# A change to a kernel

A Trainium2 kernel in Tile. Each change is traced through the code before it is run; then its result is given, and at the end why.

## The inputs

From the reference program:

~~~python
D_MODEL = 1024
BATCH = 1
SEQ = 512
DEPTH = 2
MIX_WIDTH = D_MODEL
GDN_WIDTH = MIX_WIDTH // 2
GDN_HEAD_DIM = 128
GDN_HEADS = GDN_WIDTH // GDN_HEAD_DIM
CONV_K = 4
CHUNK = 64
S5_WIDTH = MIX_WIDTH - GDN_WIDTH
S5_GROUP = 16
S5_GROUPS = S5_WIDTH // S5_GROUP
S5_STATE = 64
D_FF = ((8 * D_MODEL // 3 + 127) // 128) * 128
N_MOD = 9
PROJ_WIDTH = 4 * GDN_WIDTH + 2 * GDN_HEADS + S5_WIDTH
EPS = 1e-6
kernel_name = "hybrid_gdn_s5_macaron_block"
~~~

The reference program's inputs, by name, type and shape:

~~~text
x: float32 [1, 512, 1024]
c: float32 [1, 1024]
w_mod: float32 [2, 1024, 9216]
b_mod: float32 [2, 9216]
ff1_norm_pre: float32 [2, 1024]
ff1_norm_post: float32 [2, 1024]
ff1_w_in: float32 [2, 1024, 5632]
ff1_w_out: float32 [2, 2816, 1024]
mix_norm_pre: float32 [2, 1024]
mix_norm_post: float32 [2, 1024]
mix_w_in: float32 [2, 1024, 2568]
conv_w: float32 [2, 4, 1536]
a_log: float32 [2, 4]
dt_bias: float32 [2, 4]
gdn_norm_w: float32 [2, 128]
s5_a_re: float32 [2, 32, 64]
s5_a_im: float32 [2, 32, 64]
s5_log_dt: float32 [2, 32]
s5_b_re: float32 [2, 32, 64, 16]
s5_b_im: float32 [2, 32, 64, 16]
s5_c_re: float32 [2, 32, 16, 64]
s5_c_im: float32 [2, 32, 16, 64]
s5_d: float32 [2, 32, 16]
s5_w_glu: float32 [2, 512, 512]
mix_w_out: float32 [2, 1024, 1024]
ff2_norm_pre: float32 [2, 1024]
ff2_norm_post: float32 [2, 1024]
ff2_w_in: float32 [2, 1024, 5632]
ff2_w_out: float32 [2, 2816, 1024]
~~~

## The kernel

This version passes the check below. Parts that the changes do not touch are left out, as marked.

~~~python
from contextlib import ExitStack, nullcontext
import concourse.bass as bass
import concourse.tile as tile
from concourse import mybir
from concourse._compat import with_exitstack
F32 = mybir.dt.float32
F32R = mybir.dt.float32r
I32 = mybir.dt.int32
AF = mybir.ActivationFunctionType
ALU = mybir.AluOpType
PSUM = bass.MemoryType.PSUM
DRAM = bass.MemoryType.DRAM
P = 128
T = 512
HT = 256
KD = 8
NF = 22
PASSES = ((0, 7), (7, 14), (14, 22))
UFF = 2 * NF + NF
UMIX = 20 + 2 + 8
ULAYER = 2 * UFF + UMIX
EPS = 1e-6
ROUND = 12582912.0
MASKED = -1048576.0
BASE = 16
NSLOT = 71
NHALF = 3
NSMALL = {1: 12, 2: 16, 4: 16, 8: 13, 16: 6, 128: 11}
V_NORM = 0
V_BMOD = 48
V_CONV = 120
V_GNW = 168
V_DTB = 169
V_ALOG = 185
NVEC = 201
S_ARE, S_AIM, S_LDT = 0, 16, 32
S_BRE, S_BIM, S_CRE, S_CIM, S_D2 = 0, 64, 128, 192, 256
C_ID, C_ONE, C_TRI, C_SUF, C_NEG = 0, 128, 256, 384, 512
C_BD = 640
C_BS = 672
C_LV = 704
ORDER = "2u3"
C_GM = 736
C_E = C_GM + 2
NCST = C_E + BASE
@with_exitstack
def trunk(ctx: ExitStack, tc: tile.TileContext, x_d, c, wmod, wun, vecs, wab, s5p, cst_d, out, depth=2):
    nc = tc.nc
    PE, ACT, DVE, POOL = nc.tensor, nc.scalar, nc.vector, nc.gpsimd
    const = ctx.enter_context(tc.tile_pool(name="const", bufs=1))
    big = ctx.enter_context(tc.tile_pool(name="big", bufs=1))
    vec_p = ctx.enter_context(tc.tile_pool(name="vec", bufs=2))
    ar_p = ctx.enter_context(tc.tile_pool(name="arena", bufs=NSLOT))
    hf_p = ctx.enter_context(tc.tile_pool(name="half", bufs=NHALF))
    raw_p = ctx.enter_context(tc.tile_pool(name="raw", bufs=4))
    sm_p = ctx.enter_context(tc.tile_pool(name="small", bufs=4))
    pw_p = ctx.enter_context(tc.tile_pool(name="prep", bufs=1))
    ps_mm = ctx.enter_context(tc.tile_pool(name="psmm", bufs=4, space=PSUM))
    ps_bg = ctx.enter_context(tc.tile_pool(name="psbg", bufs=4, space=PSUM))
    dr_p = ctx.enter_context(tc.tile_pool(name="dram", bufs=1, space=DRAM))
    def slot(name, dt=F32):
        return ar_p.tile([P, T], dt, tag="ar", name=name)
    def small(n, name):
        return sm_p.tile([P, n], F32, tag=f"s{n}", name=name, bufs=NSMALL[n])
    def mmps(name):
        return ps_mm.tile([P, T], F32, tag="mm", name=name)
    def bgps(name):
        return ps_bg.tile([P, T], F32, tag="bg", name=name)
    def q4(t):
        return t.rearrange("p (c i) -> p c i", c=4)
    def col(t, n):
        return t.rearrange("p (a b) -> p a b", b=1).to_broadcast([P, t.shape[1], n])
    def rep(t, n):
        return t.rearrange("p (a b) -> p a b", a=1).to_broadcast([P, n, t.shape[1]])
    x = big.tile([P, 4, 1024], F32, name="x")
    scr = big.tile([P, T], F32, name="scr")
    cst = const.tile([P, NCST], F32, name="cst")
    crow = [slot(f"crow{i}") for i in range(2)]
    for i in range(2):
        nc.sync.dma_start(out=crow[i][0:1], in_=c[:, i * T:i * T + T])
    nc.scalar.dma_start(out=cst[:, :2 * P], in_=cst_d[:, :2 * P])
    for tg in range(4):
        nc.sync.dma_start(out=x[:, tg], in_=x_d[:, tg])
    ident = cst[:, C_ID:C_ID + P]
    ones = cst[:, C_ONE:C_ONE + P]
    tri = cst[:, C_TRI:C_TRI + P]
    suf = cst[:, C_SUF:C_SUF + P]
    cb = const.tile([P, 1024], F32, name="cb")
    identr = const.tile([P, P], F32R, name="identr")
    sufr = const.tile([P, P], F32R, name="sufr")
    negr = const.tile([P, P], F32R, name="negr")
    def rest():
        behind(nc.scalar.dma_start(out=cst[:, 2 * P:], in_=cst_d[:, 2 * P:]))
        POOL.tensor_copy(identr, ident)
        POOL.tensor_copy(sufr, suf)
        POOL.tensor_copy(negr, cst[:, C_NEG:C_NEG + P])
    after = {}
    def behind(i):
        if "act" in after:
            order(i, after["act"])
        return i
    def order(i, j):
        tc.add_manual_dep(i.ins, j.ins.name, mybir.DependencyInfo(
            mybir.DependencyClass.NoSync, mybir.DependencyReason.DATA), reason="off the critical path")
    first = {}
    junk = const.tile([P, P], F32, name="junk")
    POOL.memset(junk[:, 0:1], 0.0)
    vec = {}
    mod = {}
    def load_vec(l):
        vec[l] = vec_p.tile([P, NVEC], F32, tag="vec", name=f"vec{l}")
        behind(nc.scalar.dma_start(out=vec[l], in_=vecs[l]))
        mod[l] = vec_p.tile([P, 72], F32, tag="mod", name=f"mod{l}")
    def gen_mod(l, tiles):
        for n in tiles:
            w = raw_p.tile([P, 1024], F32, tag="raw", name=f"wm{l}_{n}")
            nc.sync.dma_start(out=w, in_=wmod[l, n])
            m = small(1, f"ma{l}_{n}")
            DVE.scalar_tensor_tensor(w, w, 1.0, cb, op0=ALU.mult, op1=ALU.mult, accum_out=m)
            DVE.tensor_tensor(mod[l][:, n:n + 1], m, vec[l][:, V_BMOD + n:V_BMOD + n + 1], op=ALU.add)
            yield
    def modvec(l, i):
        return mod[l][:, 8 * i:8 * i + 8]
    def scale_pre(l, s):
        A = vec_p.tile([P, 8], F32, tag="A", name=f"A{l}_{s}")
        DVE.scalar_tensor_tensor(A, modvec(l, 3 * s + 1), 1.0, vec[l][:, V_NORM + 16 * s:V_NORM + 16 * s + 8],
                                 op0=ALU.add, op1=ALU.mult)
        DVE.tensor_scalar(A, A, 32.0, None, op0=ALU.mult)
        return A
    def scale_post(l, s):
        G = vec_p.tile([P, 8], F32, tag="G", name=f"G{l}_{s}")
# ... lines 132 to 135 left out
        gt = pw_p.tile([P, P], F32, tag="gt", name=f"Gt{l}_{s}")
        DVE.tensor_copy(gt[0:8], ps[0:8, 0:P])
        d = dr_p.tile([1, 1024], F32, tag="grow", name=f"Gd{l}_{s}", bufs=2)
# ... lines 139 to 143 left out
    bg = []
    def prio(n):
        return tc.high_priority(n) if n else nullcontext()
    def traced():
        return nc.cur_bb.bb.instructions
    def pin(start, engines):
        last = {}
        for i in traced()[start:]:
            if i.engine in engines:
                if i.engine in last:
                    tc.add_manual_dep(i, last[i.engine].name, mybir.DependencyInfo(
                        mybir.DependencyClass.NoSync, mybir.DependencyReason.DATA), reason="program order")
                last[i.engine] = i
    def spread(units, **gens):
        bg.extend([g, n / units, 0.0] for g, n in gens.values())
    def tick():
        for e in list(bg):
            e[2] += e[1]
            while e[2] >= 1:
                e[2] -= 1
                if next(e[0], bg) is bg:
                    bg.remove(e)
                    break
    def drain():
        while bg:
            for e in list(bg):
                if next(e[0], bg) is bg:
                    bg.remove(e)
    class Weights:
        def __init__(self):
            self.i = self.p = 0
            self.q = {}
            self.late = []
        def load(self):
            l, n = divmod(self.p, ULAYER)
            raw = raw_p.tile([P, 1024], F32, tag="raw", name=f"w{l}_{n}")
            nc.sync.dma_start(out=raw, in_=wun[l, n])
            self.p += 1
            return raw
        def high(self, raw, nm):
            hi = [slot(f"wh{nm}_{j}", F32R) for j in range(2)]
            for j in range(2):
                ACT.copy(hi[j], raw[:, j * T:j * T + T])
            return hi
        def low(self, raw, hi, nm):
            lo = [slot(f"wl{nm}_{j}", F32R) for j in range(2)]
            for j in range(2):
                n = nm % ULAYER - UFF
                e = POOL if 16 <= n < 26 else DVE
                e.tensor_tensor(lo[j], raw[:, j * T:j * T + T], hi[j].bitcast(F32), op=ALU.subtract)
            return lo
        def prep(self):
            nm = self.p
            raw = self.load()
            hi = self.high(raw, nm)
            self.q[nm] = (hi, self.low(raw, hi, nm))
        def prefetch(self, n, defer=0):
            for i in range(n):
                if self.p < depth * ULAYER:
                    if i < n - defer:
                        self.prep()
                    else:
                        nm = self.p
                        raw = self.load()
                        self.late.append((raw, self.high(raw, nm), nm))
        def lows(self):
            for raw, hi, nm in self.late:
                self.q[nm] = (hi, self.low(raw, hi, nm))
            self.late.clear()
        def get(self, look):
            self.lows()
            while self.p < min(depth * ULAYER, self.i + 1 + look):
                self.prep()
            self.i += 1
            return self.q.pop(self.i - 1)
    W = Weights()
    def mm3(ps, w, j, h, sl, start, stop):
        hi, lo = [t[j // 4][:, j % 4 * P:j % 4 * P + P] for t in w]
        PE.matmul(ps, hi, h[0][:, sl], start=start, stop=False)
        PE.matmul(ps, hi, h[1][:, sl], start=False, stop=False)
        mark["pe"] = PE.matmul(ps, lo, h[0][:, sl], start=False, stop=stop)
    def mmo(ps, w, g, tg, start, stop):
        hi, lo = w
        gh, gl = [t[:, tg * P:tg * P + P] for t in g]
        PE.matmul(ps, gh, hi, start=start, stop=False)
        PE.matmul(ps, gh, lo, start=False, stop=False)
        mark["pe"] = PE.matmul(ps, gl, hi, start=False, stop=stop)
    def rsqrt(v, name):
        n = v.shape[1]
        y, t = small(n, name + "y"), small(n, name + "t")
        yi = y.bitcast(I32)
        DVE.tensor_scalar(yi, v.bitcast(I32), 1, None, op0=ALU.logical_shift_right)
        DVE.tensor_scalar(yi, yi, -1.0, float(0x5f3759df), op0=ALU.mult, op1=ALU.add)
        DVE.tensor_tensor(t, y, y, op=ALU.mult)
        DVE.tensor_tensor(t, t, v, op=ALU.mult)
        DVE.scalar_tensor_tensor(t, t, -10.0 / 3, t, op0=ALU.add, op1=ALU.mult)
        DVE.scalar_tensor_tensor(y, t, 5.0, y, op0=ALU.add, op1=ALU.mult)
        DVE.tensor_tensor(t, y, y, op=ALU.mult)
        DVE.scalar_tensor_tensor(t, t, -27.0 / 1024, v, op0=ALU.mult, op1=ALU.mult)
        DVE.scalar_tensor_tensor(y, t, 0.5625, y, op0=ALU.add, op1=ALU.mult)
        return y
    HALF = (slice(0, HT), slice(HT, T))
    FULL = slice(0, T)
    def half(name):
        return hf_p.tile([P, HT], F32, tag="hf", name=name)
    def warm(n):
        for _ in range(n):
            PE.matmul(first["spare"], ones, cst[:, :2 * P], start=True, stop=True)
    def new_h(name):
        return [(slot(f"{name}h{k}", F32R), slot(f"{name}l{k}", F32R)) for k in range(KD)]
    class Out:
        def __init__(self, l, s, name, part):
            self.name = name
            self.G = scale_post(l, s)
            self.last = l == depth - 1 and s == 2
            self.part = part
            self.r, self.y = {}, {}
            self.n = {}
            self.next = (l, s + 1) if s < 2 else (l + 1, 0)
            self.h = None
# ... lines 264 to 303 left out
        def norm(self, s, name):
            v = small(1, name + "v")
            DVE.tensor_scalar(v, s[:, 0:1], s[:, 1:2], 1024 * EPS, op0=ALU.add, op1=ALU.add)
            return rsqrt(v, name)
        def turn(self, i, hp, w0, w1):
            start = mark["n"]
            def upto(n):
                while mark["n"] < start + n:
                    yield
# ... lines 313 to 334 left out
        def evac(self, bank, b, i):
            (p0, p1), ks = (bank[:, :HT], bank[:, HT:]), (2 * b, 2 * b + 1)
            (h0, l0), (h1, l1) = [[t[:, HALF[i]] for t in self.h[k]] for k in ks]
            A0, A1 = [self.A[:, k:k + 1] for k in ks]
            s0, s1 = [self.sh[:, k:k + 1] for k in ks]
            t0, t1 = [half(f"{self.name}t{i}{k}") for k in ks]
            DVE.tensor_scalar(t1, p1, A1, s1, op0=ALU.mult, op1=ALU.add)
            ACT.activation(h0, p0, AF.Identity, scale=A0, bias=s0)
            DVE.scalar_tensor_tensor(t0, p0, A0, h0.bitcast(F32), op0=ALU.mult, op1=ALU.subtract)
            ACT.copy(h1, t1)
            DVE.tensor_tensor(l1, t1, h1.bitcast(F32), op=ALU.subtract)
            ACT.activation(l0, t0, AF.Identity, bias=s0)
    side = []
    mark = {"n": 0}
    def step():
        mark["n"] += 1
        while side:
            try:
                next(side[0])
                break
            except StopIteration:
                side.pop(0)
    def flush():
        while side:
            step()
    def finish(o, i):
        if i == 0:
            W.prefetch(6 if o.part else 6, 0 if o.part else 2)
        else:
            W.prefetch(2 if o.part else 2)
        if not o.last:
            if o.part:
                a = ((24,36) if i else (12, 24)) if o.next[1] else ((24,36) if i else (12, 24))
            else:
                a = (16,34) if i else (16, 26)
            side.append(o.turn(i, (200 if i else 400) if o.next[1] == 1 else (200 if i else 400), *a))
# ... lines 371 to 386 left out
        def w(dh, n):
            u, j = divmod(dh * KD + n, 2)
            return [t[j] for t in hold_w[u]]
# ... lines 390 to 412 left out
    KO = (4, 5, 6, 7, 0, 1, 2, 3)
    hold_w = {}
    LOOK = 3
    def ff(l, s, h):
        name = f"f{l}{s}"
        part = {}
        def getw(look=LOOK, ticks=True):
            w = W.get(look)
            if ticks:
                tick()
            return w
        def evac(j, sl, pg, pu, g):
            n = sl.stop - sl.start
            sg = (half if n == HT else slot)(f"{name}sg{j}")
            ACT.activation(sg, pg[:, :n], AF.Silu)
            DVE.tensor_tensor(sg, sg, pu[:, :n], op=ALU.mult)
            after["act"] = ACT.copy(g[0][:, sl], sg)
            DVE.tensor_tensor(g[1][:, sl], sg, g[0].bitcast(F32)[:, sl], op=ALU.subtract)
        g = {}
        def newg(j):
            g[j] = (slot(f"{name}gh{j}", F32R), slot(f"{name}gl{j}", F32R))
# ... lines 434 to 477 left out
                    def unit(kk):
                        u, j = divmod(dh * nk + kk, 2)
                        if u not in hold:
                            hold[u] = getw(ticks=dh == 1)
                        return [t[j] for t in hold[u]]
# ... lines 483 to 495 left out
    def gen_prep(l):
        sp = pw_p.tile([P, 48], F32, tag="sp", name=f"sp{l}")
        behind(nc.sync.dma_start(out=sp, in_=s5p[l, :, 0:48]))
        def tiny(nm):
            return pw_p.tile([P, 16], F32, tag="t" + nm, name=f"t{nm}{l}")
        def mul(o, a, b):
            DVE.tensor_tensor(o, a, b, op=ALU.mult)
        def add(o, a, b):
            DVE.tensor_tensor(o, a, b, op=ALU.add)
        def sub(o, a, b):
            DVE.tensor_tensor(o, a, b, op=ALU.subtract)
        def ts(o, a, s1, s2, o0, o1):
            DVE.tensor_scalar(o, a, s1, s2, op0=o0, op1=o1)
        t1, t2 = tiny("1"), tiny("2")
        def cm(nm, ar, ai, br, bi):
            orr, oi = tiny(nm + "r"), tiny(nm + "i")
            mul(t1, ar, br)
            mul(t2, ai, bi)
            sub(orr, t1, t2)
            mul(t1, ar, bi)
            mul(t2, ai, br)
            add(oi, t1, t2)
            return orr, oi
        aim = sp[:, S_AIM:S_AIM + 16]
        ar, dt, mag, th = tiny("ar"), tiny("dt"), tiny("mag"), tiny("th")
        ACT.activation(dt, sp[:, S_LDT:S_LDT + 16], AF.Exp)
        neg[l] = vec_p.tile([P, 16], F32, tag="neg", name=f"neg{l}")
# ... lines 523 to 530 left out
        DVE.tensor_scalar(kq, kq, ROUND, None, op0=ALU.subtract)
# ... lines 532 to 539 left out
        DVE.scalar_tensor_tensor(s, s, 1.0, r, op0=ALU.add, op1=ALU.mult)
# ... lines 541 to 544 left out
        DVE.tensor_scalar(c2, c2, 1.0, None, op0=ALU.add)
# ... lines 546 to 559 left out
        r4 = vec_p.tile([P, 16], F32, tag="r4", name=f"r4{l}")
# ... lines 561 to 584 left out
        if l == 0:
            s5d["t"] = dr_p.tile([4, P, 7 * T], F32, tag="s5d", name="s5d")
        dram = s5d["t"]
        gm = cst[:, C_GM:C_GM + 2]
        def pmul(o, a, b):
            POOL.tensor_tensor(o, a, b, op=ALU.mult)
# ... lines 591 to 598 left out
        def params(ch):
            t = pw_p.tile([P, 384], F32, tag="bc", name=f"pr{l}{ch}bc")
            behind(nc.sync.dma_start(out=t, in_=s5p[l, :, 48 + 384 * ch:432 + 384 * ch]))
            return t
        def close(ch, nm, w, c, er, ei, c0r, c0n, dd, qg, diag):
# ... lines 604 to 620 left out
            gs = pw_p.tile([P, P], F32, tag="gs", name=nm + "gs")
# ... lines 622 to 635 left out
        for ch in range(4):
            qs = slice(4 * ch, 4 * ch + 4)
            def a2(v):
                return col(v[:, qs], 16)
            def q3(v):
                return v.rearrange("p (q h) -> p q h", h=16)
            def part_h(off):
                return q3(bc[:, off:off + 64])
            def at(v, t):
                return v.rearrange("p (q t h) -> p t q h", q=4, t=4)[:, t]
            def gmask(o, v):
                pmul(o.rearrange("p (q g h) -> p q g h", q=4, g=2),
                     v.rearrange("p q (a h) -> p q a h", a=1).to_broadcast([P, 4, 2, 16]),
                     gm.rearrange("p (a g b) -> p a g b", a=1, b=1).to_broadcast([P, 4, 2, 16]))
            def diag(i, src, ch=ch):
                for g in range(2):
                    v = dram[ch, 64 * g:64 * g + 64, i * T:i * T + T].rearrange("p (q g n) -> p q g n", q=4, g=2)
                    nc.sync.dma_start(out=v[:, :, g], in_=src(g))
            nm = f"pr{l}{ch}"
            h1 = q3(pw_p.tile([P, 64], F32, tag="k1", name=nm + "k1"))
            h2 = q3(pw_p.tile([P, 64], F32, tag="k2", name=nm + "k2"))
            def step(o_r, o_i, i_r, i_i, m_r, m_i):
                pmul(h1, i_r, m_r)
                pmul(h2, i_i, m_i)
                POOL.tensor_tensor(o_r, h1, h2, op=ALU.subtract)
                pmul(h1, i_r, m_i)
                pmul(h2, i_i, m_r)
                POOL.tensor_tensor(o_i, h1, h2, op=ALU.add)
# ... lines 664 to 673 left out
            c0r = pw_p.tile([P, P], F32, tag="c0r", name=nm + "c0r")
            c0n = pw_p.tile([P, P], F32, tag="c0n", name=nm + "c0n")
            cin = q3(pw_p.tile([P, 64], F32, tag="cin", name=nm + "cin"))
# ... lines 677 to 718 left out
        for _ in range(4):
# ... lines 720 to 722 left out
    NPREP = 15 + 4 * 19 + 4
    def gen_s5(l, utc, res, nm0, chunks):
        for ch in chunks:
# ... lines 726 to 728 left out
            def table(i):
                t = slot(nm + f"tb{i}")
                nc.sync.dma_start(out=t, in_=s5d["t"][ch, :, i * T:i * T + T])
                return t
# ... lines 733 to 736 left out
            U = slot(nm + "U")
# ... lines 738 to 742 left out
            for q in range(4):
                PE.matmul(q4(vi)[:, q], q4(mbi)[:, q], q4(U)[:, q], start=True, stop=True)
            t = [slot(nm + f"t{i}") for i in range(4)]
            DVE.tensor_tensor(t[0], er, vr, op=ALU.mult)
# ... lines 747 to 750 left out
            DVE.tensor_tensor(t[0], t[0], t[1], op=ALU.add)
            POOL.tensor_tensor(t[2], t[2], t[3], op=ALU.subtract)
            yield
            wr, wi = t[1], t[3]
            for q in range(4):
                rr = s5r[l][:, 4 * ch + q:4 * ch + q + 1].to_broadcast([P, P])
                DVE.tensor_tensor_scan(q4(wr)[:, q], rr, q4(t[0])[:, q], 0.0, op0=ALU.mult, op1=ALU.add)
            for q in range(4):
                rr = s5r[l][:, 4 * ch + q:4 * ch + q + 1].to_broadcast([P, P])
                DVE.tensor_tensor_scan(q4(wi)[:, q], rr, q4(t[2])[:, q], 0.0, op0=ALU.mult, op1=ALU.add)
            yield
            cr, cn, dm = table(2), table(3), table(4).rearrange("p (t g q h) -> p q g t h", t=4, g=2, q=4)
# ... lines 763 to 765 left out
            DVE.tensor_tensor(g[2], er, wi, op=ALU.mult)
            POOL.tensor_tensor(g[3], ei, wr, op=ALU.mult)
            yield
            sr, si = t[1], t[3]
            POOL.memset(q4(sr)[:, :, 0:1], 0.0)
            POOL.memset(q4(si)[:, :, 0:1], 0.0)
            DVE.tensor_tensor(q4(sr)[:, :, 1:], q4(g[0])[:, :, :P - 1], q4(g[1])[:, :, :P - 1], op=ALU.subtract)
            POOL.tensor_tensor(q4(si)[:, :, 1:], q4(g[2])[:, :, :P - 1], q4(g[3])[:, :, :P - 1], op=ALU.add)
            yield
            py = bgps(nm + "y")
            for q in range(4):
                PE.matmul(q4(py)[:, q], q4(U)[:, q], dm[:, q], start=True, stop=False)
                PE.matmul(q4(py)[:, q], q4(sr)[:, q], q4(cr)[:, q], start=False, stop=False)
                PE.matmul(q4(py)[:, q], q4(si)[:, q], q4(cn)[:, q], start=False, stop=True)
            ytc = slot(nm + "ytc")
            ACT.activation(ytc.rearrange("p (t a h) -> p a t h", t=4, a=8),
# ... lines 782 to 786 left out
            y, yh, yl = slot(nm + "yf"), slot(nm + "yh", F32R), slot(nm + "yl", F32R)
            ACT.copy(y.rearrange("p (c t) -> p t c", t=4), q4(ps))
            ACT.copy(yh, y)
            DVE.tensor_tensor(yl, y, yh.bitcast(F32), op=ALU.subtract)
            res[ch] = (y, yh, yl)
            yield
    def gen_decay(gates, decs, name, wait):
        beta, gh, gr, eg = gates
        trig = {}
        for a, b in ((0, 2), (2, 4)):
            for hd in range(a, b):
                hs = slice(4 * hd, 4 * hd + 4)
                trig[hd] = [slot(f"{name}h{hd}tg{i}", F32R) for i in range(2)]
                for o, i in zip(trig[hd], (gh, gr)):
                    POOL.tensor_tensor(q4(o), rep(tri, 4), col(i[:, hs], P), op=ALU.mult)
            yield
            for hd in range(a, b):
                pg = bgps(f"{name}h{hd}pg")
                PE.matmul(pg, sufr, trig[hd][0], start=True, stop=False)
                PE.matmul(pg, sufr, trig[hd][1], start=False, stop=False)
                PE.matmul(q4(pg), identr, rep(negr, 4), start=False, stop=True)
                dec = decs[hd] = slot(f"{name}h{hd}dec")
                e = ACT.activation(dec, pg, AF.Exp)
            for i in wait:
                order(i, e)
            wait.clear()
        wait.append(None)
    def gen_pair(l, pr, qkv, gates, decs, zs, yk, done, name):
        v = vec[l]
        beta, gh, gr, eg = gates
        hds = (2 * pr, 2 * pr + 1)
        nms = [f"{name}h{hd}" for hd in hds]
        nm = f"{name}g{pr}"
        js = slice(8 * pr, 8 * pr + 8)
        q, k, vv, kt, dec = [[None, None] for _ in range(5)]
        TWO = range(2)
        def e8(t, n):
            return t.rearrange("p (j n) -> p j n", j=8)[:, :, 0:n] if n else t
        def tr(src, n):
            ps = bgps(n)
            for c in range(4):
                PE.transpose(q4(ps)[:, c], q4(src)[:, c], ident)
            return ps
        def mm4(n, a, b):
            ps = bgps(n)
            for c in range(4):
                PE.matmul(q4(ps)[:, c], q4(a)[:, c], q4(b)[:, c], start=True, stop=True)
            return ps
        ss = small(16, nm + "ss")
        for i in TWO:
            while (hds[i], 2) not in qkv:
                yield
            q[i], k[i], vv[i] = [qkv.pop((hds[i], n)) for n in range(3)]
            tk = tr(k[i], nms[i] + "tk")
            for c in range(4):
                ACT.activation(junk, q4(tk)[:, c], AF.Square, accum_out=ss[:, 8 + 4 * i + c:9 + 4 * i + c])
            kt[i] = slot(nms[i] + "kt")
            ACT.copy(kt[i], tk)
            tk = None
            yield
            tq = tr(q[i], nms[i] + "tq")
            for c in range(4):
                ACT.activation(junk, q4(tq)[:, c], AF.Square, accum_out=ss[:, 4 * i + c:4 * i + c + 1])
            tq = None
            yield
        while hds[1] not in decs:
            yield
        dec = [decs.pop(hd) for hd in hds]
        DVE.tensor_scalar(ss, ss, EPS, None, op0=ALU.add)
        s2 = small(8, nm + "s2")
        DVE.reciprocal(s2, ss[:, 8:16])
        DVE.tensor_tensor(s2, s2, beta[:, js], op=ALU.mult)
        yield
        U = [None, None]
        cu, cx = slot(nm + "cu"), slot(nm + "cx")
        ud, xc = [t.rearrange("p (j n) -> p j n", j=8) for t in (cu[:, :HT], cu[:, HT:])]
        xt, pe = [t.rearrange("p (j n) -> p j n", j=8) for t in (cx[:, :HT], cx[:, HT:])]
        for i in TWO:
            pu = mm4(nms[i] + "pu", k[i], k[i])
            U[i] = slot(nms[i] + "U")
            for c in range(4):
                ACT.activation(q4(U[i])[:, c], q4(pu)[:, c], AF.Copy, scale=s2[:, 4 * i + c:4 * i + c + 1])
            pu = None
            DVE.tensor_tensor(U[i], U[i], dec[i], op=ALU.mult)
            for g in range(4):
                gs = slice(32 * g, 32 * g + 32)
                ACT.copy(ud[gs, 4 * i:4 * i + 4], q4(U[i])[gs, :, gs])
        nb = 32 // BASE
        uc = small(8 * BASE, nm + "uc")
        DVE.tensor_tensor(pe, ud, rep(cst[:, C_BS:C_BS + 32], 8), op=ALU.mult)
        DVE.tensor_tensor(e8(uc, BASE), pe[:, :, 0:BASE], pe[:, :, BASE:32], op=ALU.add)
        yield
        at = [None, None]
        for i in TWO:
            pa = mm4(nms[i] + "pa", k[i], q[i])
            at[i] = slot(nms[i] + "at")
            DVE.tensor_tensor(at[i], pa, dec[i], op=ALU.mult)
            dec[i] = pa = None
        r16 = rsqrt(ss, nm + "r")
        ir, sq, sp = small(8, nm + "ir"), small(8, nm + "sq"), small(8, nm + "sp")
        DVE.tensor_tensor(ir, ss[:, 8:16], r16[:, 8:16], op=ALU.mult)
        DVE.tensor_scalar(sq, r16[:, 0:8], float(P) ** -0.5, None, op0=ALU.mult)
        DVE.scalar_tensor_tensor(sp, sq, 1.0 / P, sq, op0=ALU.mult, op1=ALU.mult)
        yield
        xb, xs = small(8 * BASE, nm + "xb"), small(8 * BASE, nm + "xs")
        DVE.tensor_copy(e8(xb, BASE), rep(cst[:, C_E:C_E + BASE], 8))
        for s in range(BASE - 1, 0, -1):
            b3, s3 = [e8(t, BASE)[:, :, s:] for t in (xb, xs)]
            DVE.stream_shuffle(s3, b3, mask=[BASE * (i // BASE) + s for i in range(32)])
            DVE.tensor_tensor(s3, s3, e8(uc, BASE)[:, :, s:s + 1].to_broadcast([P, 8, BASE - s]), op=ALU.mult)
            DVE.tensor_tensor(b3, b3, s3, op=ALU.subtract)
            if s % 3 == 0:
                yield
        DVE.tensor_tensor(xc.rearrange("p j (b s) -> p j b s", s=BASE),
                          cst[:, C_BD:C_BD + 32].rearrange("p (a b s) -> p a b s", a=1, s=BASE)
                          .to_broadcast([P, 8, nb, BASE]),
                          xb.rearrange("p (j a s) -> p j a s", j=8, a=1).to_broadcast([P, 8, nb, BASE]), op=ALU.mult)
        uc = xb = xs = b3 = s3 = None
        G4 = [slice(32 * g, 32 * g + 32) for g in range(4)]
        DVE.transpose(cx[:, :HT], cu[:, HT:])
        yield
        def bg8(n, w):
            return bgps(nm + n)[:, :8 * w].rearrange("p (j n) -> p j n", j=8)
        pp = bg8("pp0", 32)
        for j in range(8):
            for g in G4:
                PE.matmul(pp[g, j], ud[g, j], xt[g, j], start=True, stop=True)
        DVE.tensor_tensor(pe, pp, rep(cst[:, C_LV:C_LV + 32], 8), op=ALU.mult)
        yield
        px = bg8("px0", 32)
        for j in range(8):
            for g in G4:
                PE.matmul(px[g, j], pe[g, j], xc[g, j], start=True, stop=True)
        DVE.tensor_tensor(xc, xc, px, op=ALU.subtract)
        DVE.transpose(cx[:, :HT], cu[:, HT:])
        X4 = slot(nm + "X4")
        x4 = X4.rearrange("p (j n) -> p j n", j=8)
        POOL.memset(X4, 0.0)
        for n, g in enumerate(G4):
            ACT.copy(x4[g, :, 32 * (n % 2):32 * (n % 2) + 32], xc[g])
        yield
        pp = bg8("pp1", 32)
        for j in range(8):
            for lo, hi in ((0, 1), (2, 3)):
                PE.matmul(pp[G4[hi], j], q4(U[j // 4])[G4[lo], j % 4, G4[hi]], xt[G4[lo], j], start=True, stop=True)
        for hi in (1, 3):
            ACT.copy(pe[G4[hi]], pp[G4[hi]])
        yield
        px = bg8("px1", 32)
        for j in range(8):
            for lo, hi in ((0, 1), (2, 3)):
                PE.matmul(px[G4[lo], j], pe[G4[hi], j], xc[G4[hi], j], start=True, stop=True)
        for lo in (0, 2):
            DVE.tensor_scalar(x4[G4[lo], :, 32:64], px[G4[lo]], -1.0, None, op0=ALU.mult)
        yield
        cu = cx = ud = xc = xt = pe = None
        H2 = (slice(0, 64), slice(64, P))
        pt = bg8("pt2", 64)
        for j in range(8):
            PE.matmul(pt[H2[0], j], x4[H2[0], j], ident[H2[0], H2[0]], start=True, stop=True)
        Z = slot(nm + "Z")
        z8 = Z.rearrange("p (j n) -> p j n", j=8)
        ACT.copy(Z[H2[0]], pt[H2[0]].rearrange("p j n -> p (j n)"))
        X = [slot(n + "X") for n in nms]
        for i in TWO:
            POOL.memset(q4(X[i])[H2[1], :, H2[0]], 0.0)
            for b in H2:
                ACT.copy(q4(X[i])[b, :, b], x4[b, 4 * i:4 * i + 4])
        kc, vb = [None, None], [None, None]
        for i in TWO:
            tv = tr(vv[i], nms[i] + "tv")
            vb[i] = slot(nms[i] + "vb")
            for c in range(4):
                ACT.activation(q4(vb[i])[:, c], q4(tv)[:, c], AF.Copy, scale=ir[:, 4 * i + c:4 * i + c + 1])
            vv[i] = tv = None
        yield
        pp = bg8("pp2", 64)
        for j in range(8):
            PE.matmul(pp[H2[1], j], q4(U[j // 4])[H2[0], j % 4, H2[1]], z8[H2[0], j], start=True, stop=True)
        ACT.copy(Z[H2[1]], pp[H2[1]].rearrange("p j n -> p (j n)"))
        for i in TWO:
            kc[i] = slot(nms[i] + "kc")
            hs = 4 * hds[i]
            POOL.tensor_tensor(q4(kc[i]), q4(kt[i]), col(eg[:, hs:hs + 4], P), op=ALU.mult)
            POOL.tensor_tensor(q4(kt[i]), q4(kt[i]), col(eg[:, 16 + hs:20 + hs], P), op=ALU.mult)
        yield
        px = bg8("px2", 64)
        for j in range(8):
            PE.matmul(px[H2[0], j], z8[H2[1], j], x4[H2[1], j], start=True, stop=True)
        for i in TWO:
            DVE.tensor_scalar(q4(X[i])[H2[0], :, H2[1]], px[H2[0], 4 * i:4 * i + 4], -1.0, None, op0=ALU.mult)
        U = Z = z8 = X4 = x4 = pp = px = pt = None
        yield
        for i in TWO:
            pk = mm4(nms[i] + "pk", kc[i], X[i])
            ACT.activation(kc[i], pk, AF.Copy, scale=-1.0)
            pk = None
        o = [slot(n + "o") for n in nms]
        om = small(8, nm + "om")
        S = [None, None]
        yield
        m2 = lambda t, n: t.rearrange("p (i c) -> p i c", i=2)[:, :, 2 * n:2 * n + 2]
        r2 = lambda t: t.rearrange("p (i c) -> p i c", i=2)
        yt = {}
        def finish(n):
            cs, sl = slice(2 * n, 2 * n + 2), HALF[n]
            mv = small(4, nm + f"mv{n}")
            DVE.tensor_tensor(r2(mv), m2(sp, n), m2(om, n), op=ALU.mult)
            DVE.tensor_scalar(mv, mv, EPS, None, op0=ALU.add)
            rr = rsqrt(mv, nm + f"rr{n}")
            DVE.tensor_tensor(r2(rr), m2(sq, n), r2(rr), op=ALU.mult)
            for i in TWO:
                o2 = q4(o[i])[:, cs]
                DVE.tensor_tensor(o2, o2, col(rr[:, 2 * i:2 * i + 2], P), op=ALU.mult)
            yield
            for i, hd in enumerate(hds):
                while zs[hd] is None:
                    yield
                pt = bgps(nms[i] + f"pon{n}")
                for c in range(2):
                    PE.transpose(pt[:, c * P:c * P + P], q4(o[i])[:, 2 * n + c], ident)
                if n == 0:
                    yt[i] = (zs[hd], slot(nms[i] + "yh", F32R), slot(nms[i] + "yl", F32R))
                y, yh, yl = [t[:, sl] for t in yt[i]]
                DVE.scalar_tensor_tensor(y, pt[:, :HT], v[:, V_GNW:V_GNW + 1], y, op0=ALU.mult, op1=ALU.mult)
                ACT.copy(yh, y)
                DVE.tensor_tensor(yl, y, yh.bitcast(F32), op=ALU.subtract)
                yk[hd] = yt[i][1:]
                done[n].add(hd)
                if i == 0:
                    yield
        for c in range(4):
            pb, vn, Sn = {}, {}, {}
            for i, hd in enumerate(hds):
                n = nms[i]
                pb[i] = q4(bgps(n + f"pb{c}"))
                vn[i] = small(P, n + f"vn{c}")
                PE.matmul(pb[i][:, 0], q4(X[i])[:, c], q4(vb[i])[:, c], start=True, stop=c == 0)
                if c:
                    PE.matmul(pb[i][:, 0], q4(kc[i])[:, c], S[i], start=False, stop=True)
                ACT.activation(vn[i], pb[i][:, 0], AF.Copy, scale=s2[:, 4 * i + c:4 * i + c + 1])
            yield
            for i, hd in enumerate(hds):
                n = nms[i]
                if c < 3:
                    PE.matmul(pb[i][:, 1], q4(kt[i])[:, c], vn[i], start=True, stop=True)
                if c:
                    PE.matmul(pb[i][:, 2], q4(q[i])[:, c], S[i], start=True, stop=True)
                PE.matmul(pb[i][:, 3], q4(at[i])[:, c], vn[i], start=True, stop=True)
                if c < 3:
                    Sn[i] = small(P, n + f"S{c}")
                if c == 0:
                    DVE.tensor_copy(Sn[i], pb[i][:, 1])
                    ACT.copy(q4(o[i])[:, 0], pb[i][:, 3])
                else:
                    if c < 3:
                        DVE.scalar_tensor_tensor(Sn[i], S[i], eg[:, 32 + 4 * hd + c:33 + 4 * hd + c], pb[i][:, 1],
                                                 op0=ALU.mult, op1=ALU.add)
                    o1 = small(P, n + f"o1{c}")
                    ACT.activation(o1, pb[i][:, 2], AF.Copy, scale=eg[:, 4 * hd + c:4 * hd + c + 1])
                    DVE.tensor_tensor(q4(o[i])[:, c], o1, pb[i][:, 3], op=ALU.add)
                ACT.activation(junk, q4(o[i])[:, c], AF.Square, accum_out=om[:, 4 * i + c:4 * i + c + 1])
# ... lines 1049 to 1054 left out
    def mixer(l, h):
        name = f"m{l}"
        v = vec[l]
        def conv(o, src, m, sl=FULL):
            a, b = sl.start, sl.stop
            w = [v[:, V_CONV + 4 * m + j:V_CONV + 4 * m + j + 1] for j in range(4)]
            ACT.activation(o[:, sl], src[:, sl], AF.Copy, scale=w[3])
            for s in (1, 2, 3):
                i = max(a, s)
                DVE.scalar_tensor_tensor(o[:, i:b], src[:, i - s:b - s], w[3 - s], o[:, i:b], op0=ALU.mult, op1=ALU.add)
            after["act"] = ACT.activation(o[:, sl], o[:, sl], AF.Silu)
            if m % 4 > 1 and None not in wait:
                wait.append(after["act"])
            return o
        wait = []
        wab_f = pw_p.tile([P, 64], F32, tag="wabf", name=name + "wabf")
        nc.sync.dma_start(out=wab_f, in_=wab[l])
        wab_r = pw_p.tile([P, 128], F32R, tag="gs", name=name + "wabr")
        w3, r3 = wab_f.rearrange("p (k m) -> p k m", m=8), wab_r.rearrange("p (k m) -> p k m", m=16)
        DVE.tensor_copy(r3[:, :, 0:8], w3)
        DVE.tensor_tensor(r3[:, :, 8:16], w3, r3[:, :, 0:8].bitcast(F32), op=ALU.subtract)
        abf = slot(name + "abf")
        qkv = {}
        ws = [W.get(6 - i) for i in range(6)]
        raws = [slot(f"{name}r{i}") for i in range(6)]
        for sl in HALF:
# ... lines 1081 to 1104 left out
        def gate(nm, n=16):
            return pw_p.tile([P, n], F32, tag="g" + nm, name=f"{name}g{nm}")
# ... lines 1107 to 1114 left out
        DVE.tensor_scalar(beta, beta, 1.0, None, op0=ALU.add)
# ... lines 1116 to 1118 left out
        ACT.activation(e1, ax, AF.Exp, scale=-1.0)
        DVE.tensor_scalar(w1, e1, 1.0, None, op0=ALU.add)
        DVE.tensor_scalar(d1, w1, -1.0, None, op0=ALU.add)
        DVE.tensor_tensor(d1, e1, d1, op=ALU.subtract)
        ACT.activation(w1, w1, AF.Ln)
        DVE.tensor_tensor(w1, w1, d1, op=ALU.add)
        DVE.scalar_tensor_tensor(w1, xg, 0.0, w1, op0=ALU.max, op1=ALU.add)
        DVE.scalar_tensor_tensor(g, w1, -1.0, neg[l], op0=ALU.mult, op1=ALU.mult)
        gh = pw_p.tile([P, 16], F32R, tag="ggh", name=name + "ggh")
        DVE.tensor_copy(gh, g)
        gr = gate("gr")
        DVE.tensor_tensor(gr, g, gh.bitcast(F32), op=ALU.subtract)
# ... lines 1131 to 1133 left out
        eg = gate("eg", 48)
        ACT.activation(eg, ps[:, :48], AF.Exp)
        yk = [None] * KD
        zs = [None] * 4
# ... lines 1138 to 1143 left out
        def main_u():
            wu = [W.get(3 - i) for i in range(4)]
            tt = [slot(f"{name}utc{ch}") for ch in range(4)]
            for t in range(4):
                pu = mmps(f"{name}u{t}")
                for k in range(KD):
# ... lines 1150 to 1152 left out
                    PE.matmul(pu, ht[1], hi, start=False, stop=False)
                    PE.matmul(pu, ht[0], lo, start=False, stop=k == KD - 1)
                    if k % 2:
                        yield
                for ch in range(4):
                    ACT.copy(tt[ch].rearrange("p (a t h) -> p t a h", a=8, t=4)[:, t],
                             q4(pu)[:, ch].rearrange("p (a h) -> p a h", a=8))
            utc[:] = tt
        def main_qkv(hd):
            for i in range(3):
                w = W.get(3)
                ps = mmps(f"{name}p{hd}{i}")
                for k in range(KD):
                    mm3(ps, w, k, h[k], FULL, k == 0, k == KD - 1)
                    if k % 2:
                        yield
                qkv[hd, i] = conv(slot(f"{name}c{hd}{i}"), ps, 4 * i + hd)
        def main1():
            for i in ORDER:
                yield from main_u() if i == "u" else main_qkv(int(i))
        pso = {}
        def main2():
            for hd in range(4):
# ... lines 1176 to 1182 left out
                ACT.activation(z, ps, AF.Silu)
                zs[hd] = z
            while None in s5y:
                yield
            for d in range(4):
# ... lines 1188 to 1197 left out
                DVE.tensor_tensor(y, sg, s5y[d][0], op=ALU.mult)
                ACT.copy(yh, y)
                DVE.tensor_tensor(yl, y, yh.bitcast(F32), op=ALU.subtract)
                yk[4 + d] = (yh, yl)
            s5y.clear()
            while yk[0] is None or yk[1] is None:
                yield
            for dh in range(2):
# ... lines 1206 to 1211 left out
                        mmo(pso[tg, dh], [t[j] for t in hold_w[u]], yk[KO[n]], tg, n == 0, False)
                        if n % 2:
                            yield
                for u in range(4 * dh, 4 * dh + 4):
                    if u not in hold_w:
                        hold_w[u] = W.get(min(3, 7 - u))
            yield from tail_mix(o, yk, pso, fin)
        o = Out(l, 1, name + "o", None)
        fin = (set(), set())
        mk = lambda pr: gen_pair(l, pr, qkv, gates, decs, zs, yk, fin, name)
        m1, m2 = main1(), main2()
        active = [gen_decay(gates, decs, name, wait), mk(0), *s5]
        m = m1
        started = 1
        done, acc = object(), 0.0
        while active or m is not None:
            for c in list(active):
                if next(c, done) is done:
                    active.remove(c)
            acc += (9,1,2)[0 if m is m1 else 1 if zs[3] is None else 2]
            while acc >= 1:
                acc -= 1
                if m is not None and next(m, done) is done:
                    m = m2 if m is m1 else None
            while started < 2 and (2 * started, 2) in qkv:
                active.append(mk(started))
                started += 1
        return o.h
    def startup_mod(k):
        w = {}
        for n in (8 + k, k):
            for j in range(2):
                w[n, j] = slot(f"wm{n}_{j}")
                nc.sync.dma_start(out=w[n, j], in_=wmod[0, n, :, j * T:j * T + T])
        return w
    def startup_dot(w, n, split, o):
        m = [small(1, f"ma{n}_{j}") for j in range(2)]
        for j in range(2):
            c = cb[:, j * T:j * T + T]
            if j < split:
                POOL.tensor_tensor(w[n, j], w[n, j], c, op=ALU.mult)
                ACT.activation(w[n, j], w[n, j], AF.Copy, accum_out=m[j])
            else:
                DVE.scalar_tensor_tensor(w[n, j], w[n, j], 1.0, c, op0=ALU.mult, op1=ALU.mult, accum_out=m[j])
        return lambda: DVE.tensor_scalar(o, m[0], m[1], vec[0][:, V_BMOD + n:V_BMOD + n + 1], op0=ALU.add, op1=ALU.add)
    def startup(h):
        here = len(traced())
        first["spare"] = bgps("spare")[:, :2 * P]
        load_vec(0)
        wm = {0: startup_mod(0)}
        raw = {0: W.load()}
        wm[1] = startup_mod(1)
        raw[1] = W.load()
        gain = small(8, "x0g")
        sums = small(8, "x0s").rearrange("p (t j) -> p t j", j=2)
# ... lines 1267 to 1269 left out
        def xh(tg, j):
            return x[:, tg, j * T:j * T + T]
        def square(e, tg, j):
            o = sums[:, tg, j:j + 1]
            if e is DVE:
                DVE.scalar_tensor_tensor(sq, xh(tg, j), 1.0, xh(tg, j), op0=ALU.mult, op1=ALU.mult, accum_out=o)
            else:
                ACT.activation(scr, xh(tg, j), AF.Square, accum_out=o)
        def silu(i):
            ps = bgps(f"cb{i}")
            PE.matmul(ps, ones[0:1], crow[i][0:1], start=True, stop=True)
            ACT.activation(cb[:, i * T:i * T + T], ps, AF.Silu)
        banks = {}
        def turn(i, b):
            ps = banks[i, b] = bgps(f"x0t{i}{b}")
            for c in range(2):
                k = 2 * b + c
                for t in range(2):
                    PE.transpose(ps[:, c * HT + t * P:c * HT + t * P + P], x[:, 2 * i + t, k * P:k * P + P], ident)
        def copy(e, i, k):
            e(xs[k][:, HALF[i]], banks[i, k // 2][:, k % 2 * HT:k % 2 * HT + HT])
        ACT.activation(junk[:, 0:1], junk[:, 0:1], AF.Silu)
        square(ACT, 0, 0)
# ... lines 1293 to 1299 left out
        for b in range(4):
            turn(0, b)
            for k in (2 * b, 2 * b + 1):
                if k < n:
                    copy(DVE.tensor_copy, 0, k)
            if b == 1:
                square(ACT, 2, 0)
# ... lines 1307 to 1309 left out
        for k in range(n, KD):
            copy(ACT.copy, 0, k)
        DVE.scalar_tensor_tensor(v, sums[:, :, 0], 1024 * EPS, sums[:, :, 1], op0=ALU.add, op1=ALU.add)
        r = rsqrt(v, "x0")
# ... lines 1314 to 1325 left out
        hi = None
        for k in range(KD):
            A = small(1, f"A0_{k}")
# ... lines 1329 to 1364 left out
        pin(here, [e.engine for e in (ACT, DVE, POOL, nc.sync)])
# ... lines 1366 to 1378 left out
def _cols(w, n):
    return w.reshape(-1, n, 128).transpose(0, 2, 1)
def pack(inp):
    import numpy as np
    f = {k: np.asarray(v) for k, v in inp.items()}
    L = f["w_mod"].shape[0]
# ... lines 1385 to 1388 left out
    def mt(w, m):
        return w[:, m * P:(m + 1) * P].reshape(KD, P, P).transpose(1, 0, 2).reshape(P, 1024)
    def tiles(w, order):
        t = [w[k * P:(k + 1) * P, d * P:(d + 1) * P] for d, k in order]
        return [np.concatenate(t[i:i + 8], axis=1) for i in range(0, len(t), 8)]
    def halves(w, order):
        t = [w[k * P:(k + 1) * P, d * T:(d + 1) * T] for d, k in order]
        return [np.concatenate(t[i:i + 2], axis=1) for i in range(0, len(t), 2)]
    def ffu(wi, wo, head=False):
        u = []
        if head:
            c = np.concatenate([wi[:, m * P:(m + 1) * P] for j in range(4) for m in (j, NF + j)], axis=1)
            u += tiles(c, [(m, k) for k in range(KD) for m in range(8)])
        for j0, j1 in PASSES:
            for j in range(4 if head and j0 == 0 else j0, j1):
                u += [mt(wi, j), mt(wi, NF + j)]
            u += halves(wo, [(d, k) for d in range(2) for k in range(j0, j1)])
        return u
    wun = []
    for l in range(L):
        u = ffu(f["ff1_w_in"][l], f["ff1_w_out"][l], head=l == 0)
        wm = f["mix_w_in"][l]
        for hd in range(2):
            u += [mt(wm, i * 4 + hd) for i in range(3)]
        for hd in ORDER:
            if hd != "u":
                u += [mt(wm, i * 4 + int(hd)) for i in range(3)]
# ... lines 1416 to 1421 left out
        u += ffu(f["ff2_w_in"][l], f["ff2_w_out"][l])
        assert len(u) == ULAYER
        wun.append(np.stack(u))
    a["wun"] = np.stack(wun)
# ... lines 1426 to 1430 left out
           f["gdn_norm_w"][:, :, None], rows(f["dt_bias"]), rows(f["a_log"])], axis=2)
    a["wab"] = f["mix_w_in"][:, :, 2048:2056].reshape(L, KD, P, 8).transpose(0, 2, 1, 3)
    gp = lambda v: v.reshape(L, 16, 2, 64).transpose(0, 2, 3, 1).reshape(L, P, 16)
    gph = lambda v: v.reshape(L, 16, 2, 64, 16).transpose(0, 2, 3, 1, 4).reshape(L, P, 4, 64)
    ldt = np.broadcast_to(f["s5_log_dt"][:, :, None], (L, 32, 64))
    d = np.broadcast_to(f["s5_d"].reshape(L, 1, 4, P), (L, P, 4, P))
    a["s5p"] = np.concatenate(
        [gp(f["s5_a_re"]), gp(f["s5_a_im"]), gp(ldt), np.concatenate(
            [gph(f["s5_b_re"]), gph(f["s5_b_im"]), gph(f["s5_c_re"].transpose(0, 1, 3, 2)),
             gph(f["s5_c_im"].transpose(0, 1, 3, 2)), d], axis=3).reshape(L, P, 1536)], axis=2)
    i = np.arange(P)
    lo, hi = i[:, None], i[None, :]
    m = [lo == hi, lo >= 0 * hi, lo <= hi, lo > hi]
    neg = np.where(lo <= hi, 0.0, MASKED)
    lo, hi = lo % 32, hi[:, :32]
    bd = [lo // BASE == hi // BASE, (lo // BASE == hi // BASE) & (lo < hi), lo // BASE == hi // BASE + 1]
    gm = np.stack([i < 64, i >= 64], axis=1)
    a["cst"] = np.concatenate([*m, neg, *bd, gm, lo % BASE == hi[:, :BASE]], axis=1).astype(np.float32)
    return {k: np.ascontiguousarray(v, dtype=np.float32) for k, v in a.items()}
_ORDER = ["x", "c", "wmod", "wun", "vecs", "wab", "s5p", "cst"]
def kernel(**inputs):
    import numpy as np
    import concourse.bacc as bacc
    from concourse.bass_utils import run_bass_kernel_spmd
    nc = bacc.Bacc("TRN2", target_bir_lowering=False, num_devices=1)
    packed = pack(inputs)
    arrays, args = {}, []
    for name in _ORDER:
        a = packed[name]
        arrays[f"in_{name}"] = a
        args.append(nc.dram_tensor(f"in_{name}", a.shape, mybir.dt.from_np(a.dtype), kind="ExternalInput").ap())
    args.append(nc.dram_tensor("out_0", (P, 4, 1024), F32, kind="ExternalOutput").ap())
# ... lines 1463 to 1468 left out
~~~

## The check

Each version is built for the chip and then run in the instruction-level simulator with its race detector on. The run must end, and the outputs must be finite and agree with the reference within bounds. A version can fail by a data race, a semaphore race, a deadlock, NaN or inf, wrong values, a read of memory that it has not written, or a refusal by the build. The simulator fills memory that was never written with NaN and refuses most reads of bytes that still belong to an earlier tile. Tile gives a tile its slot at its first write; tiles of one tag take their slots in the order in which the code first writes them, while other ready work may be reordered; a deadlock over slots is found when the kernel is built.

## Change 1, to the kernel above

~~~diff
--- before.py
+++ after.py
@@ -39,7 +39,7 @@
 C_BD = 640
 C_BS = 672
 C_LV = 704
-ORDER = "2u3"
+ORDER = "23u"
 C_GM = 736
 C_E = C_GM + 2
 NCST = C_E + BASE
@@ -183,7 +183,9 @@
         def high(self, raw, nm):
             hi = [slot(f"wh{nm}_{j}", F32R) for j in range(2)]
             for j in range(2):
-                ACT.copy(hi[j], raw[:, j * T:j * T + T])
+                i = ACT.copy(hi[j], raw[:, j * T:j * T + T])
+                if 10 <= nm % ULAYER - UFF < UMIX:
+                    order(i, mark["pe"])
             return hi
         def low(self, raw, hi, nm):
             lo = [slot(f"wl{nm}_{j}", F32R) for j in range(2)]
@@ -1224,11 +1226,12 @@
         m = m1
         started = 1
         done, acc = object(), 0.0
+        here = len(traced())
         while active or m is not None:
             for c in list(active):
                 if next(c, done) is done:
                     active.remove(c)
-            acc += (9,1,2)[0 if m is m1 else 1 if zs[3] is None else 2]
+            acc += 1.4
             while acc >= 1:
                 acc -= 1
                 if m is not None and next(m, done) is done:
@@ -1236,6 +1239,7 @@
             while started < 2 and (2 * started, 2) in qkv:
                 active.append(mk(started))
                 started += 1
+        pin(here, [PE.engine])
         return o.h
     def startup_mod(k):
         w = {}
~~~

### Trace

1. The diff, in order. `ORDER` becomes "23u", read by `main1` and `pack`. `high` adds a NoSync edge from the ACT copies of mixer units 10 to 29 to `mark["pe"]`. The mixer loop advances `m` by 1.4 per round instead of 9, 1 or 2. `here` and `pin(here, [PE.engine])` chain every TensorE instruction traced in the loop; the tags concerned are "ar" (71 slots), "bg" (4 banks), "mm" (4 banks) and "s128" (11).

2. Do the weights still match their consumers? `pack` walks `for hd in ORDER` and emits three units per digit; `main1` walks the same string with three `W.get(3)` per digit and four for "u". The "u" branch of `pack` falls in omitted lines. Both visible sides read one constant, so nothing printed mismatches.

3. Is `mark["pe"]` defined and traced earlier? `mm3` and `mmo` set it, and the feed-forward precedes the mixer. The condition excludes units below 10. The edge runs from a new copy back to an older matmul, so alone it forms no cycle. It carries no data, so data synchronisation still comes from the tile accesses.

4. What does `pin` remove? Each PE instruction now follows its traced predecessor. Slots are already taken in code order. If a first write lacks a slot, and its holder is released by a PE instruction traced later, TensorE formerly could run that instruction first. After the pin it cannot, once an earlier PE instruction depends on the blocked write. Trace order must therefore fit 71 slots and 4 banks at such places.

5. Rounds at 1.4. `main_qkv(2)` yields 3 × 4 = 12 times, `main_qkv(3)` 12, `main_u` 16. `(2, 2)` appears at the 13th advance, about round 10; `(3, 2)` at the 25th, round 18; `utc` at the 41st, about round 30. z projections come only after that, so `zs[0]` is at round 30 or later.
Pair 0 runs from round 1 and needs 21 yields before its chain, starting near round 22. Its `finish` contains `while zs[hd] is None: yield`. Where `finish` is called sits in omitted lines, but its outputs cannot complete before round 30.
Pair 1 begins at 10, stalls on `(3, 2)` until 18, and reaches its chain near 37.

6. Arena occupancy near rounds 30 to 33, in trace order. `h` holds 8 × 2 = 16, needed by the later projections. Weights: the current unit plus three ahead is 4 × 4 = 16. `utc` has 4. Pair 0 holds q, kt, at, X, vb, kc and o, 14, if its chain is unfinished. Pair 1 in its triangular solve holds q, kt, U, at, X, vb in pairs plus X4 and Z, 14, and vv until transposed, 2. That is 66. A z tile and yh/yl for pair 0 bring it to about 69.
An S5 chunk adds U, four `t` tiles and several tables: `U = slot(...)`, `t = [slot(...) for i in range(4)]`, `table(i)`. With at least 7, the sum is 76, above 71. Exact S5 lifetimes are partly omitted, and the pair 0 figure depends on the hidden call to `finish`.

7. Can the blocked S5 write be rescued? Its own matmuls, such as `PE.matmul(q4(vi)[:, q], q4(mbi)[:, q], q4(U)[:, q]...)`, consume such tiles and are pinned ahead of the later z matmuls, chain matmuls and transposes that would free h, weights or pair slots. Those frees need TensorE, which stands at the S5 matmul. That closes a cycle.

8. "bg" banks. `pb[i]` opens two banks and holds them across a `yield`. If both chains run in opposite phase, four banks are open when `gen_s5` asks for `vi`; the closing matmul is traced later and pinned behind. With equal phase, pair 0 plus two S5 banks fits four. Whether the chains overlap depends on the omitted lines, so this is possible rather than certain.

9. Remaining places. `pso` uses "mm" only within the single main generator, so its order is that of the trace. Matmul operands, flags, shapes and PSUM destinations are unaltered; no new bytes are read, so no NaN or stale read arises. Tile still generates the semaphores, so no race appears.

10. Weighing: numbers and operands survive. The exposed point is the PE pin combined with slow main progress, which keeps h, weights, both pairs and S5 alive together, leaving the arena over 71 with no TensorE reordering. The forecast is a slot deadlock found at build, held with moderate confidence because some lifetimes are omitted.

Verdict before the run: it deadlocks (chance of passing: 39 in 100).

### Result

The version deadlocked.

~~~text
DeadlockException: Deadlock detected!
Tile w0_90_6852 (needed by I-6853, InstDMACopy from kernel.py::180) is waiting for a slot of tag 'raw' of pool 'raw' (bufs=4); all of that tag's slots are held by w0_86_6160, w0_87_6343, w0_88_6555, w0_89_6773.
Tile m0s2vi_6085 (needed by I-6090, InstMatmult from kernel.py::746) is waiting for a slot of tag 'bg' of pool 'psbg' (bufs=4); all of that tag's slots are held by m0s0vi_6049, m0s1vi_6067, m0s1vr_6066, m0s2vr_6084.
Tile m0s0t2_6060 (needed by I-6065, InstTensorTensor from kernel.py::751) is waiting for a slot of tag 'ar' of pool 'arena' (bufs=71); all of that tag's slots are held by Gr0_10_4836, Gr0_11_4837, f00ohh0_4044, f00ohh1_4046, f00ohh2_4048, f00ohh3_4050, f00ohh4_4052, f00ohh5_4054, f00ohh6_4056, f00ohh7_4058, f00ohl0_4045, f00ohl1_4047, f00ohl2_4049, f00ohl3_4051, f00ohl4_4053, f00ohl5_4055, f00ohl6_4057, f00ohl7_4059, m0c0_4441, m0c20_4966, m0c22_5142, m0c30_5230, m0c32_5464, m0c3_4459, m0g1X4_5989, m0g1cu_5594, m0g1cx_5595, m0h0X_5430, m0h0at_5051, m0h0kc_5501, m0h0o_5562, m0h0vb_5443, m0h1X_5 [cut]
If the tiles on a line above must be live at the same time, raise bufs= for their tag or give some of them another tag.
  line 1467, in kernel: with tile.TileContext(nc) as tc:
~~~

## Trying a fix

Steps 6 to 8 found it: `m0s0t2` lacks one of 71 "ar" slots, while `m0s0vi`, `m0s1vi`, `m0s1vr` and `m0s2vr` fill "bg". Three S5 chunks are open together; the holder list is cut. A repair must limit the chunks alive beside `h`, the weights and the pairs, keeping pin and order.

~~~diff
--- before.py
+++ after.py
@@ -726,4 +726,6 @@
     def gen_s5(l, utc, res, nm0, chunks):
         for ch in chunks:
+            while ch and res[ch - 1] is None:
+                yield
             while utc[ch] is None:
                 yield
~~~

Each chunk now starts only when its predecessor has set `res`, so one chunk of about 9 to 14 slots replaces at least three, and S5 takes at most two "bg" banks beside the two of a chain. The z projections and pair 0 are then traced while S5 is under way and free slots. The estimate peaks near 71 while pair 1 runs its chain. The left-out S5 lifetimes and the grouping of `chunks` remain the risk. Chance of passing: 62 in 100.

The patched version passed the check.

The run bears out that S5 chunks open together caused the deadlock. The message shows them in all four banks, but its cut list prints none of their arena tiles, so their share of the 71 slots is inferred. The patched version was not run on a chip. "Steps 6 to 8 found it" is too strong: step 6 counts one chunk and step 8 two S5 banks. The patch cures the fault and keeps the whole change, but gives up the overlap between chunks; whether two at once would fit is untested. The 9 to 14 slots and the bank count rest partly on left-out lines.

## Why change 1 failed

Slots and banks are handed out in code order, and `pin(here, [PE.engine])` holds each TensorE instruction of the loop behind the one traced before it. A matmul that waits for a bank therefore holds back all later matmuls, those that would release arena tiles included. Here the bank waits on an elementwise product, the product waits on an arena slot, and the arena's releases for `h` and the pairs stand behind the matmul. The message gives the two waits. That the instruction which first writes `m0s0t2` is a product that reads and so frees `m0s0vi` is inferred, because its line is left out. The last link comes from the code.

The mixer loop steps every active generator once a round, so the S5 chunks opened their tiles side by side. At 1.4 and with "23u" they did so late, with the z projections still to come. Before the change TensorE work was free to be reordered, `m1` advanced 9 per round and "u" came before "3". With the chunks in turn, the pin, the rate and the order all hold.

On a chip. The build stops while the instructions are being ordered, so no program exists and nothing reaches a chip.

The trace in hindsight. Steps 4 and 7 decided it: the pin removes the reordering that frees a full arena. The patched version shows that the pin alone is not fatal; here it took several S5 chunks open together as well. Step 6 is false in its inventory: "X, vb in pairs plus X4 and Z". Counting yields after the stall that ends at round 18, pair 1 makes X, Z and vb at round 34, outside 30 to 33, so the sum of 76 is not the real composition. It also counts one S5 chunk where at least three are in flight, and pair 0's kt, which the list no longer holds for head 0. Step 8 is false at "pair 0 plus two S5 banks fits four": the S5 chunks alone hold all four banks and ask for a fifth, so its chain overlap was not needed. Step 7 is right that TensorE stands at an S5 matmul, but false as to why: I-6090 waits for a "bg" bank, and the write without an arena slot, m0s0t2, is an elementwise instruction whose result the `vi` matmul does not consume. Steps 5, 6 and 8 leaned on omitted lines.

To carry over. When a change pins one engine to trace order, list at each slot wait which tiles of the full tag are released only by later instructions of that engine, or by instructions of other engines that wait for them, and count every generator that can run in the same round, not one.
